# A change to a kernel

A Trainium2 kernel in raw Bass. Each change is traced through the code before it is run; then its result is given, and at the end why.

## The inputs

From the reference program:

~~~python
D_MODEL = 1024
BATCH = 1
SEQ = 256
DEPTH = 2
DEC_BATCH = 8
DEC_SEQ = 8
PAST_LEN = 1024
PAGE_SIZE = 128
H_A = 6
H_B = 6
H_C = 4
N_HEADS_TOT = H_A + H_B + H_C
D_HEAD = D_MODEL // N_HEADS_TOT
D_MIX = N_HEADS_TOT * D_HEAD
D_C = D_HEAD // 2
H_IDX = 8
D_IDX = D_HEAD
TOPK_MAX = 256
DIL_CFG = ((128, 1), (512, 4), (2048, 16))
A_WIN = 2048
N_BUCKETS = 32
MAX_DIST = 128
D_FF = 4 * D_MODEL
Q_BLOCK = 128
DN_ALPHA = (2 * DEPTH) ** 0.25
DN_BETA = (8 * DEPTH) ** -0.25
LN_EPS = 1e-5
PROJ_SIZES = (H_A * D_HEAD, H_A * D_HEAD, H_A * D_HEAD,
              H_B * D_HEAD, H_B * D_HEAD, H_B * D_HEAD,
              H_IDX * D_IDX, D_IDX, H_IDX,
              H_C * 2 * D_C, H_C * 2 * D_C, H_C * 2 * D_C)
N_IN = sum(PROJ_SIZES)
kernel_name = 'hybrid_dilated_dsa_diff_decoder'
~~~

The reference program's inputs, by name, type and shape:

~~~text
x_prompt: float32 [1, 256, 1024]
x_sample: float32 [8, 8, 1024]
cache_a_k: float32 [2, 8, 1024, 6, 64]
cache_a_v: float32 [2, 8, 1024, 6, 64]
cache_b_k: float32 [2, 80, 128, 6, 64]
cache_b_v: float32 [2, 80, 128, 6, 64]
cache_b_ik: float32 [2, 80, 128, 64]
cache_c_k: float32 [2, 80, 128, 4, 2, 32]
cache_c_v: float32 [2, 80, 128, 4, 64]
page_table: int32 [8, 8]
c_prompt: float32 [1, 1024]
c_sample: float32 [8, 1024]
rel_bias: float32 [32, 16]
w_ada_mix: float32 [2, 1024, 3072]
b_ada_mix: float32 [2, 3072]
w_in: float32 [2, 1024, 3656]
lam: float32 [2, 4, 32]
subln_g: float32 [2, 64]
w_o: float32 [2, 1024, 1024]
ln1_g: float32 [2, 1024]
ln1_b: float32 [2, 1024]
w_ada_mlp: float32 [2, 1024, 3072]
b_ada_mlp: float32 [2, 3072]
w_up: float32 [2, 1024, 4096]
w_down: float32 [2, 4096, 1024]
ln2_g: float32 [2, 1024]
ln2_b: float32 [2, 1024]
~~~

## The kernel

This version passes the check below. Parts that the changes do not touch are left out, as marked.

~~~python
import math
from contextlib import ExitStack
import numpy as np
import concourse.bass as bass
from concourse import mybir
F32 = mybir.dt.float32
BF16 = mybir.dt.bfloat16
I32 = mybir.dt.int32
ALU = mybir.AluOpType
ACT = mybir.ActivationFunctionType
AX_X = mybir.AxisListType.X
ds = bass.ds
P = 128
D = 1024
KD = D // P
DEPTH = 2
# ... lines 17 to 20 left out
T = TP + TS
# ... lines 22 to 41 left out
QI, QA, QB, QC, KA, KB, KC, KI, WI = 0, 4, 7, 10, 12, 15, 18, 20, 21
NZ = 22
VA, VB, VC = 0, 384, 768
ADA_T, V_T, FEAT_T, WO_T, UP_T, DOWN_T = 24, 8, 20, 8, 32, 32
RING = 4
V_AT = ADA_T
FEAT_AT = V_AT + V_T
ADA2_AT = FEAT_AT + FEAT_T
WO_AT = ADA2_AT + ADA_T
UP_AT = WO_AT + WO_T
DOWN_AT = UP_AT + UP_T
TILES = DOWN_AT + DOWN_T
AT = {"mix": 0, "v": V_AT, "feat": FEAT_AT, "mlp": ADA2_AT, "wo": WO_AT, "up": UP_AT, "down": DOWN_AT}
def some(kind, l, first, last):
    return [(kind, l, i) for i in range(first, last)]
def weave(dense, ada):
    out, taken = [], 0
    for n, d in enumerate(dense):
        upto = len(ada) // 2 * (n + 1) // len(dense) * 2
        out += [d, *ada[taken:upto]]
        taken = upto
    return out
INDEXED = [QI + i for i in range(4)]
FEATS = [QA, QA + 1, QA + 2, KA, KA + 1, KA + 2, QC, KC]
LATE = [QC + 1, KC + 1, QB, QB + 1, QB + 2, KB, KB + 1, KB + 2]
MADE = INDEXED + [KI, WI] + FEATS + LATE
# ... lines 68 to 76 stand in the diff
    return dense[:1] + weave(dense[1:13], BESIDE[l]) + dense[13:]
START = [2, 1]
DOTS = [{6: 2, 7: 2, 8: 3, 9: 3, 10: 3, 11: 3}, {5: 2, 6: 2, 7: 2, 8: 2, 9: 2, 10: 3, 11: 3}]
def dots_behind(l, n):
    upto = [sum(c for m, c in DOTS[l].items() if m < x) for x in (n, n + 1)]
    return range(*upto)
FIRST = some("mix", 0, 0, 16)
INDEX = [[("feat", l, m) for m in INDEXED] for l in range(DEPTH)]
PROJ = [proj_tiles(l) for l in range(DEPTH)]
# ... lines 86 to 92 stand in the diff
REP = 16
G = 32
RC = 2 * G
A_W = NPG * HA * DH
ROW = 1024
K_AT, CK_AT, CV_AT, V_AT_ = 0, NPG * 384, NPG * 512, NPG * 640
SLOT = NPG * ROW
CHECKED = "every page number was checked where the indexer's keys of the first layer were loaded"
UNITS = 2 * NB
ITEMS = 16
PAGES = NPG * 16
PAIRS = NB // 2
# ... lines 105 to 108 left out
    def __init__(self, sem, per, depth=0, each=1):
        self.sem, self.per, self.each, self.spare = sem, per, each, depth * each
# ... lines 111 to 126 left out
def program(nc, a, out):
    ctx = ExitStack()
    with ctx:
        def sb(name, shape, dt=F32):
            return ctx.enter_context(nc.sbuf_tensor(name, shape, dt))
        def sem(name):
            return ctx.enter_context(nc.semaphore(name))
        xT = sb("xT", [P, KD, T])
        hT = sb("hT", [P, KD, T])
        oT = sb("oT", [P, KD, T])
        zT = sb("zT", [P, NZ, T])
        vp = sb("vp", [P, 2, D])
# ... lines 139 to 154 left out
        onehot = big[0:34, 0:NDIST]
        distb = big[0:H, 2048:2048 + NDIST]
        qs = sb("qs", [P, 2, P])
        qi = sb("qi", [P, PAIRS, 2, HI * NT])
        wall = sb("wall", [P, PAIRS, TS])
        rnew = sb("rnew", [P, PAIRS * NT])
        S = sb("S", [P, 2, L])
        znew = sb("znew", [P, 2 * (TS - NT) + NT])
        ptbuf = sb("ptbuf", [P, 9 * P])
        PT = ptbuf[:, :].rearrange("p (j r) -> p j r", j=9)
        osb = sb("osb", [P, P])
        workbuf = sb("workbuf", [P, L])
# ... lines 167 to 172 stand in the diff
        sel = sb("sel", [P, L], BF16)
        psc = sb("psc", [P, 384])
        psel = sb("psel", [P, 384], BF16)
        adaT = sb("adaT", [P, 2 * DEPTH, 24, NCOND])
        par_all = sb("par_all", [P, DEPTH, NPAR])
        gain = sb("gain", [P, KD, NCOND])
        shift = sb("shift", [P, KD, NCOND])
        sumG = sb("sumG", [P, G])
        sq = sb("sq", [P, 2, T])
        rstd = sb("rstd", [P, T])
        tmp = sq[:, 0, :]
        ident = sb("ident", [P, P])
# ... lines 185 to 207 left out
        nmx = sb("nmx", [P, 2, 4])
        sm = sb("sm", [P, 2, 4])
        rs = sb("rs", [P, 2, 4])
        mxi, nmxi, smi, rsi = (sb(f"{n}i", [P, 4]) for n in ("mx", "nmx", "sm", "rs"))
        psel_at = [TP, 0]
        dist_s = nc.dram_tensor("dist_sample", [H, REP, NDIST], F32, kind="Internal").ap()
        psf = ctx.enter_context(nc.psum_tensor("psf", [P, 8 * 512], F32))
        bank = [psf[:, 512 * i:512 * i + 512] for i in range(8)]
        passed = sem("passed")
        ld_cond = sem("ld_cond")
        ld_first = sem("ld_first")
        ld_x = sem("ld_x")
# ... lines 220 to 225 stand in the diff
        ld_v = [sem(f"ld_v{s}") for s in range(2)]
        ld_ck = [sem(f"ld_ck{s}") for s in range(2)]
        ld_cv = [sem(f"ld_cv{s}") for s in range(2)]
        ld_dist = sem("ld_dist")
        st_dist = sem("st_dist")
        st_a = sem("st_a")
        st_state = sem("st_state")
        st_y = sem("st_y")
        zeroed = sem("zeroed")
        dist_ps = sem("dist_ps")
        dist_sb = sem("dist_sb")
        sig_exp = sem("sig_exp")
# ... lines 238 to 241 left out
        tile_used = sem("tile_used")
# ... lines 243 to 281 left out
        i_tset = Signal(sem("i_tset"), ITEMS)
        i_o = Signal(sem("i_o"), ITEMS, 1)
        i_out = Signal(sem("i_out"), ITEMS, 1)
        gn_sq = Signal(sem("gn_sq"), 2)
        gn_ps = Signal(sem("gn_ps"), 2)
        gn_std = Signal(sem("gn_std"), 2)
        gn_set = Signal(sem("gn_set"), 2)
        res_set = Signal(sem("res_set"), 2 * KD)
        ln_sq = Signal(sem("ln_sq"), 2 * KD)
        ln_acc = Signal(sem("ln_acc"), 2 * (KD - 1), 2)
        ln_mm = Signal(sem("ln_mm"), 2)
        ln_msq = Signal(sem("ln_msq"), 2)
        ln_var = Signal(sem("ln_var"), 2)
# ... lines 295 to 300 stand in the diff
        block = ctx.enter_context(nc.Block())
        first = [(ident[:], a["ident"]), (par_all[:, :, 0:P_NLAM], a["params"]),
                 (relb[0:32, :], a["rel_bias"]), (relb[32:34, :], a["relrows"]), (onehot, a["onehot"]),
                 (S[:, 0, 0:DEPTH * 4 * DC], a["lam"].to_broadcast([P, DEPTH * 4 * DC])), (ismap1[:], a["ismap1"]),
                 (ptab[:], a["page_table"]), (zscale[:], a["zscale"])]
        consts = [(ident16[:], a["ident16"]), (onesd[:], a["onesd"]), (oneshd[:], a["oneshd"]),
                  (rep[:], a["rep"]), (tmask[:], a["tmask"]), (selB[0:TS], a["selB"]),
                  (turnO[3 * G:, 6 * NT:], a["sumC"][0:G, 0:2 * NT]), (cmask[:], a["cmask"]), (smask[:], a["smask"])]
        N_FIRST = 16 * len(first)
        N_CONST = 16 * len(consts)
        N_DIST = 16 * (HA + HB + 2 * HC + P // REP)
        UNIT = [Unit(n) for n in range(UNITS)]
        def used(t):
            return PLACE[t] + 1
        def in_bank(m):
            return bank[(2, 5, 6, 7)[m]]
# ... lines 317 to 326 left out
        def mean_bank(j):
            return bank[(2, 0)[j]]
# ... lines 329 to 337 left out
        def _(sp):
            def load(t):
                kind, l, i = t
                n = PLACE[t]
                if n >= RING:
                    sp.wait_ge(tile_used, n - RING + 1)
                sp.dma_start(ring[:, n % RING].rearrange("p k m -> p (k m)"),
                             a["tiles"][l * TILES + AT[kind] + i]).then_inc(ld_w[n % RING], 16)
            def copy_cache(l, n):
                b, p0 = n // 4, 32 * (n % 4)
                sp.dma_start(out["cache_a"][l * NB + b, p0:p0 + 32, :],
                             a["cache_a"][l * NB + b, p0:p0 + 32, :]).then_inc(st_a, 16)
            def pages(b, why=None):
                sp.sem_inc(passed, 1)
# ... lines 352 to 355 left out
            def load_pages(l, at, pool, w0, dst, signal):
                for j in range(NPG):
                    sp.dma_start(dst[:, j, :], pool[ds(at[j] + l * N_PHYS, 1), :, w0:w0 + dst.shape[2]]
# ... lines 359 to 361 left out
            def load_a(l, u, half, *fours):
                for e in fours:
                    n, at = A_W // 2, (K_AT, V_AT_)[half]
                    sp.dma_start(kv[:, u.s, at + n * e:at + n * e + n],
# ... lines 366 to 373 left out
            def load_bias(n):
                if n < HA + HB:
                    e, h = n // HA, n % HA
                    at = G * (h // 2) + NT * (h % 2)
                    sp.dma_start(sbias[e][at:at + NT, :],
                                 bass.AP(dist_s.tensor, n * row + NT - 1, [[NDIST - 1, NT], [1, L]])).then_inc(ld_dist, 16)
                elif n < HA + HB + 2 * HC:
                    r = n - HA - HB
                    at = 3 * G + r % HC * NT
                    sp.dma_start(sbias[r // HC][at:at + NT, :],
                                 bass.AP(dist_s.tensor, (HA + HB + r // 2) * row + NT - 1, [[NDIST - 1, NT], [1, L]])
                                 ).then_inc(ld_dist, 16)
                else:
                    p0 = REP * (n - HA - HB - 2 * HC)
                    sp.dma_start(pbias[p0:p0 + REP],
                                 bass.AP(dist_s.tensor, DIST0 - P - p0, [[NDIST - 1, REP], [row, H], [1, TP]])
                                 ).then_inc(ld_dist, 16)
            sp.dma_start(cT[:], a["cond"]).then_inc(ld_cond, 16)
            for t in FIRST[:12]:
                load(t)
            sp.dma_start(xT[:], a["x"]).then_inc(ld_x, 16)
# ... lines 395 to 401 stand in the diff
                sp.dma_start(wkibuf[:], a["wki"][l].rearrange("p k m -> p (k m)")).then_inc(ld_wki, 16)
                if l == 0:
                    sp.wait_ge(zeroed, 2)
                    for dst, src in consts:
                        sp.dma_start(dst, src).then_inc(ld_const, 16)
                    sp.wait_ge(ld_first, N_FIRST)
                    for b in range(2):
                        load_ik(l, b)
                at, d, biases = None, 0, 0
                for t in PROJ[l]:
                    load(t)
                    if t[0] == "mix" or t[0] == "mlp":
                        if l == 0 and d > 3 and biases < N_DIST // 16:
                            sp.wait_ge(st_dist, 16)
# ... lines 416 to 421 left out
                    if d in (2, 3):
                        if l == 0 and d == 2:
                            sp.wait_ge(st_dist, 16)
# ... lines 425 to 430 left out
                    if d in (9, 10):
                        if d == 9:
                            sp.wait_ge(sd_ps.sem, sd_ps.done(l, PAIRS - 1))
# ... lines 434 to 442 left out
                for t in MID[l][:RING - 1]:
                    load(t)
# ... lines 445 to 451 left out
                sp.wait_ge(u_s.sem, u_s.done(l, 0))
                load_keys(UNIT[2], at)
                for u in UNIT[:-2]:
                    then, after = UNIT[u.n + 2], UNIT[u.n + 3] if u.n + 3 < UNITS else None
                    at, was = pages(after.b, CHECKED) if after else None, at
                    if after:
                        sp.wait_ge(u_s.sem, u_s.done(l, u.n + 1))
                        load_keys(after, at)
                    if u.n + RING - 1 < len(MID[l]):
                        load(MID[l][u.n + RING - 1])
                    sp.wait_ge(u_o.sem, u_o.done(l, u.n))
# ... lines 463 to 467 left out
                    if u.n >= UNITS - 2 - RING:
                        load(MIXOUT[l][u.n - UNITS + 2 + RING])
                sp.wait_ge(u_o.sem, u_o.done(l, UNITS - 1))
                for m in range(4):
                    sp.dma_start(spare[m].rearrange("p k m -> p (k m)"), a["tiles"][l * TILES + UP_AT + m]
                                 ).then_inc(ld_up[m], 16)
                for t in MIXOUT[l][RING:] + GAP[l]:
                    load(t)
                d = 4
                for t in MLP[l][4:]:
                    load(t)
                    if t[0] == "up" or t[0] == "down":
                        if d == 8:
                            sp.wait_ge(up_ps.sem, up_ps.done(l, 3))
                        if l + 1 < DEPTH and 8 <= d < 56 and d % 6 == 2:
                            load_ik(l + 1, d // 6 - 1)
                        if d % 2 == 1:
                            copy_cache(l, d // 2 - 2)
                        if d == 28:
                            sp.wait_ge(v_set.sem, v_set.done(l, 7))
                            sp.dma_start(out["vs"][l], vs[0:TS, :]).then_inc(st_state, 16)
                        if d == 30:
                            sp.dma_start(out["vp"][l], vp[:]).then_inc(st_state, 16)
# ... lines 491 to 497 stand in the diff
                sp.wait_ge(ln_x.sem, ln_x.done(DEPTH - 1, KD + k))
                sp.dma_start(out["y"][:, k - 1:k + 1, :], xT[:, k - 1:k + 1, :]).then_inc(st_y, 16)
            sp.wait_ge(st_y, KD // 2 * 16)
            sp.wait_ge(st_a, DEPTH * 4 * NB * 16)
            sp.wait_ge(st_state, 48 * DEPTH)
        @block.gpsimd
        def _(pool):
            pool.memset(cz[:], 0.0)
            pool.drain()
            pool.sem_inc(zeroed, 1)
            pool.memset(epsc[:], EPS)
            for t in (qs, qi, wall, sel, selB, turnO, znew, *sbias):
                pool.memset(t[:], 0.0)
            pool.drain()
            pool.sem_inc(zeroed, 1)
            def modulate_sample(scale, add, k):
                hs = hT[:, k, TP:T].rearrange("p (b t) -> p b t", t=NT)
                pool.tensor_tensor(hs, xT[:, k, TP:T].rearrange("p (b t) -> p b t", t=NT),
                                   repeat(scale[:, k, 1:NCOND], NT), ALU.mult)
                pool.drain()
# ... lines 518 to 522 left out
            for l in range(DEPTH):
# ... lines 524 to 529 left out
                for half in range(2):
# ... lines 531 to 535 left out
                    pool.drain()
                pool.sem_inc(qi_set.sem, 1)
                for u in UNIT:
                    pool.wait_ge(z_set.sem, z_set.done(l, MADE_AT[QB + 2 if u.second else QC]))
                    pool.wait_ge(u_s.sem, u_s.free(l, u.n))
                    t0 = TP + NT * u.b
                    for half in range(2):
                        q = slice(64 * half, 64 * half + 64)
                        first = qs[q, u.s, NT * half:NT * half + NT]
                        pool.tensor_copy(bass.AP(first.tensor, first.offset, [list(first.ap[0]), [G, 3], [1, NT]]),
                                         zT[q, u.q:u.q + 3, t0:t0 + NT])
                        pool.drain()
                    for g in range(4):
                        q = slice(32 * g, 32 * g + 32)
                        pool.tensor_copy(qs[q, u.s, 3 * G + NT * g:3 * G + NT * g + NT], zT[q, u.qc, t0:t0 + NT])
                        pool.drain()
                    pool.sem_inc(q_set.sem, 1)
# ... lines 553 to 558 stand in the diff
                act.sem_inc(signal.sem, signal.spare)
            for dst, src in first:
                act.dma_start(dst, src).then_inc(ld_first, 16)
            act.wait_ge(ld_cond, 16)
            act.activation(sgm[:], cT[:], ACT.Exp, scale=-1.0).then_inc(sig_exp, 1)
            act.wait_ge(lam_sum, 1)
            act.activation(ls[:], ls[:], ACT.Exp).then_inc(lam_exp, 1)
            def ada_out(t):
                n = ada_group(t)
                act.wait_ge(tile_used, used(t))
                if n:
                    act.wait_ge(ada_tp, n)
                act.activation(adarow[:], bank[3], ACT.Copy).then_inc(ada_row, 1)
            ada_out(FIRST[3])
            for g in range(1, 4):
                ada_out(FIRST[4 * g + 3])
# ... lines 575 to 580 left out
                                                                 [mybir.EngineType.Activation], min_val=0, max_val=N_PHYS - 1,
                                                                 skip_runtime_bounds_check_because=why)
                return at
            def load_ik(b):
                at = pages(b)
                for j in range(NPG):
                    act.dma_start(ik[b][:, j, :], a["pool_ik"][ds(at[j], 1)].rearrange("o p w -> (o p) w")
                                  ).then_inc(ld_ik[b], 16)
            act.wait_ge(ld_first, N_FIRST)
            load_ik(4)
            load_ik(5)
            act.wait_ge(zeroed, 2)
            for l in range(DEPTH):
# ... lines 594 to 600 stand in the diff
                act.wait_ge(z_ps.sem, z_ps.done(l, 0))
                act.activation(zT[:, KI, :], bank[0][:, 0:T], ACT.Copy).then_inc(z_set.sem, 1)
                act.wait_ge(z_ps.sem, z_ps.done(l, 1))
                act.activation(zT[0:HI, WI, :], bank[1][0:HI, 0:T], ACT.Copy, scale=float(HI) ** -0.5
                               ).then_inc(z_set.sem, 1)
                if l == 0:
                    load_ik(6)
                def dots(n):
                    w = P if n < HI else TP
                    act.wait_ge(pd_ps.sem, pd_ps.done(l, n))
                    act.wait_ge(pd_acc.sem, pd_acc.free(l, n))
                    act.activation(S[:, n % 4 // 2, 256 * (n % 2):256 * (n % 2) + w], bank[5 + n % 2][:, 0:w], ACT.Relu
# ... lines 613 to 635 left out
                for t in PROJ[l]:
                    kind, _, i = t
                    if kind == "mix" or kind == "mlp":
                        if i % 4 == 3:
                            ada_out(t)
                        continue
                    if kind == "feat":
# ... lines 643 to 648 left out
                    if kind == "v" and i % 4 == 3:
                        g = i // 4
                        act.wait_ge(tile_used, used(t))
                        act.activation(vp[:, 0, 512 * g:512 * g + 512], bank[v_bank(g, 0)], ACT.Copy).then_inc(v_set.sem, 1)
                        for h in range(2):
                            act.activation(vs[0:TS, 512 * g + 256 * h:512 * g + 256 * h + 256],
                                           bank[7][TS * h:TS * h + TS, 0:256], ACT.Copy).then_inc(v_set.sem, 1)
                        act.activation(vp[:, 1, 512 * g:512 * g + 512], bank[v_bank(g, 1)], ACT.Copy).then_inc(v_set.sem, 1)
# ... lines 657 to 663 left out
                def turned_unit(u):
                    act.wait_ge(u_tp.sem, u_tp.done(l, u.n))
                    act.wait_ge(u_o.sem, u_o.free(l, u.n))
                    act.activation(PT[0:TS, NPG, :], bank[2][0:TS, 256:384], ACT.Copy).then_inc(u_nset.sem, 1)
                    for e in range(2):
                        ins = act.activation(ptbuf[:, 512 * e:512 * e + 512], bank[3 + e], ACT.Copy)
# ... lines 670 to 677 left out
                def turned_item(n):
# ... lines 679 to 681 left out
                    act.activation(PTi[:, 0:2 * w], bank[7][:, 0:2 * w], ACT.Copy).then_inc(i_tset.sem, 1)
# ... lines 683 to 697 left out
                    for k in slots[1:]:
                        turned_item(k - 1)
                        exp_item(k)
                    if u.n + 1 < len(LATE):
                        feature(LATE[u.n + 1], late_bank(u.n + 1))
                root(0)
                root(1)
                def squares(j, k):
                    act.wait_ge(res_set.sem, res_set.done(l, KD * j + k))
                    act.wait_ge(ln_acc.sem, ln_acc.free(l, (KD - 1) * j + k) if k < KD - 1
                                else ln_acc.done(l, (KD - 1) * j + k - 2))
                    act.activation(sq[:, k % 2, :], xT[:, k, :], ACT.Square).then_inc(ln_sq.sem, 1)
# ... lines 710 to 719 stand in the diff
                            act.activation(hT[:, k, 0:TP], xT[:, k, 0:TP], ACT.Identity, scale=gain[:, k, 0:1],
                                           bias=shift[:, k, 0:1]).then_inc(h_prompt.sem, 1)
                    for k in range(KD):
                        if j == 0 or l + 1 < DEPTH:
                            act.wait_ge(h_prompt.sem, h_prompt.done(l + j, KD * (1 - j) + k))
                            act.wait_ge(h_sample.sem, h_sample.done(l + j, KD * (1 - j) + k))
                        else:
                            act.wait_ge(ln_n.sem, ln_n.done(l, KD * j + k))
                        g = P_LN + 2 * KD * j + k
                        act.activation(xT[:, k, :], xT[:, k, :], ACT.Identity, scale=par_all[:, l, g:g + 1],
                                       bias=par_all[:, l, g + KD:g + KD + 1]).then_inc(ln_x.sem, 1)
                for k in range(KD):
                    squares(0, k)
                norm(0)
                for t in MLP[l]:
                    kind, _, m = t
                    if kind == "up":
                        if m < 4:
                            act.wait_ge(up_ps.sem, up_ps.done(l, m))
                        else:
                            act.wait_ge(tile_used, used(t))
# ... lines 741 to 745 left out
                    elif m % 4 == 3:
                        ada_out(t)
                norm(1)
        @block.tensor
        def _(pe):
# ... lines 751 to 758 left out
            def h_wait(l, j, k):
                pe.wait_ge(h_prompt.sem, h_prompt.done(l, KD * j + k))
                pe.wait_ge(h_sample.sem, h_sample.done(l, KD * j + k))
            def chunk(t, ps, rhs):
# ... lines 763 to 765 left out
                ins.then_inc(tile_used, 1)
            def four_by_chunks(l, j, tiles, to):
                slots = [slot_of(t) for t in tiles]
                for k in range(KD):
                    h_wait(l, j, k)
                    for m in range(4):
                        ins = pe.matmul(to(m)[:, 0:T], ring[:, slots[m], k, :], hT[:, k, :], start=k == 0,
                                        stop=k == KD - 1)
                        if k == KD - 1:
                            ins.then_inc(tile_used, 1)
            def ada_tile(t):
                n, i = ada_group(t), t[2] % 4
                if i == 0 and n:
                    pe.wait_ge(ada_row, n)
                s = slot_of(t)
                for kk in range(2):
                    c = 2 * i + kk
                    g = c % 4
                    ins = pe.matmul(bank[3][G * g:G * g + G, :], cz[:, c, :], wide(s, kk), start=c < 4, stop=c >= 4)
                ins.then_inc(tile_used, 1)
                return n if i == 3 else None
            def ada_turn(n):
                pe.wait_ge(ada_row, n + 1)
                if n:
                    pe.wait_ge(ada_set, n)
                for q in range(4):
                    ins = pe.matmul(bank[4][:, G * q:G * q + G], adarow[:, P * q:P * q + P], sumG[:], start=True,
                                    stop=True)
                ins.then_inc(ada_tp, 1)
            def sums(l, j):
                pe.wait_ge(ln_acc.sem, ln_acc.done(l, (KD - 1) * (j + 1) - 1))
                pe.matmul(mean_bank(j)[:, 0:T], onesd[:], acc[:, 0, :], start=True, stop=False)
                pe.matmul(square_bank(j)[:, 0:T], onesd[:], acc[:, 1, :], start=True, stop=False)
                pe.wait_ge(res_set.sem, res_set.done(l, KD * j + KD - 1))
                pe.matmul(mean_bank(j)[:, 0:T], onesd[:], xT[:, KD - 1, :], start=False, stop=True)
                pe.wait_ge(ln_sq.sem, ln_sq.done(l, KD * j + KD - 1))
                pe.matmul(square_bank(j)[:, 0:T], onesd[:], sq[:, (KD - 1) % 2, :], start=False, stop=True
                          ).then_inc(ln_mm.sem, 1)
            pe.wait_ge(silu_done, 1)
            for n, t in enumerate(FIRST):
                ada_tile(t)
                if n == 3:
                    pe.wait_ge(ld_first, N_FIRST)
                    for c, (u0, u1) in enumerate(((0, 512), (512, 1024), (1024, NDIST))):
                        pe.matmul(bank[c][0:H, 0:u1 - u0], relb[:], big[0:34, u0:u1], start=True, stop=True
                                  ).then_inc(dist_ps, 1)
                    pe.wait_ge(sum_set, 1)
                if n >= 4 and n % 4 == 0:
                    ada_turn(n // 4 - 1)
# ... lines 815 to 821 stand in the diff
                        ins = pe.matmul(bank[c % 2][0:m, 0:T], wki[:, k, P * (c - KI):P * (c - KI) + m], hT[:, k, :],
                                        start=k == 0, stop=k == KD - 1)
                    ins.then_inc(z_ps.sem, 1)
                def prompt_dots(n):
                    qt, h = n // HI, n % HI
                    w = P if qt == 0 else TP
                    q = slice(64 * (h % 2), 64 * (h % 2) + 64)
                    pe.wait_ge(pd_relu.sem, pd_relu.free(l, n))
                    pe.matmul(bank[5 + n % 2][:, 0:w], zT[q, QI + h // 2, P * qt:P * qt + P], zT[q, KI, 0:w],
                              start=True, stop=True).then_inc(pd_ps.sem, 1)
                def pair_dots(i):
                    for b in (2 * i, 2 * i + 1):
                        pe.wait_ge(ld_ik[b], PAGES * l + PAGES)
# ... lines 835 to 839 left out
                    pe.drain()
                    pe.sem_inc(sd_ps.sem, 1)
                def pair_sums(i):
# ... lines 843 to 848 left out
                    pe.drain()
                    pe.sem_inc(sc_ps.sem, 1)
                def beside(n):
# ... lines 852 to 867 left out
                    if d == 0:
# ... lines 869 to 873 left out
                        pe.drain()
# ... lines 875 to 953 left out
                def item_logits(n):
# ... lines 955 to 958 left out
                    for m in range(maps):
                        if m == 2:
                            pe.drain()
# ... lines 962 to 986 left out
                def item_outputs(n):
                    qt, g, w, maps = item(n)
                    pe.wait_ge(i_tset.sem, i_tset.done(l, n))
                    for kt in range(w // P):
                        ins = pe.matmul(bank[7][:, 0:2 * P], vp[:, kt, P * g:P * g + P],
                                        PTi[:, 2 * P * kt:2 * P * kt + 2 * P], start=kt == 0, stop=kt == w // P - 1)
                    ins.then_inc(i_o.sem, 1)
                def mix_out(m, *ks):
                    s = slot_of(MIXOUT[l][m])
                    for k in ks:
                        ins = pe.matmul(wo_bank(m)[:, 0:T], ring[:, s, k, :], oT[:, AT_O[k], :], start=k == 0, stop=k == KD - 1)
# ... lines 998 to 1002 left out
                for t in PROJ[l]:
                    kind, _, i = t
                    if kind == "mix" or kind == "mlp":
                        n = ada_tile(t)
                        turned = n if n is not None else turned
                        continue
                    if kind == "feat":
# ... lines 1010 to 1013 left out
                        chunk(t, bank[made % 2], hT)
                    else:
# ... lines 1016 to 1023 left out
                        for kk in range(2):
                            first, last = s + kk == 0, s == 3 and kk == 1
                            for h in range(2):
                                pe.matmul(bank[7][TS * h:TS * h + TS, 0:256], hT[:, 2 * s + kk, TP:T],
                                          wide(slot, kk)[:, 256 * h:256 * h + 256], start=first, stop=last)
                            for tt in range(2):
                                ins = pe.matmul(bank[v_bank(g, tt)], hT[:, 2 * s + kk, P * tt:P * tt + P],
                                                wide(slot, kk), start=first, stop=last)
                        ins.then_inc(tile_used, 1)
                    beside(made)
                    made += 1
                    if turned is not None:
                        ada_turn(turned)
# ... lines 1037 to 1039 left out
                chunk(MID[l][0], late_bank(0), hT)
                for u in UNIT[:-1]:
# ... lines 1042 to 1050 left out
                    if u.n + 1 < len(LATE):
                        pe.wait_ge(i_logit.sem, i_logit.done(l, slots[0]))
                        chunk(MID[l][u.n + 1], late_bank(u.n + 1), hT)
# ... lines 1054 to 1079 left out
                for m in range(4):
                    mix_out(m, 6, 7).then_inc(tile_used, 1)
                for m in range(4, KD):
                    pe.wait_ge(res_set.sem, res_set.done(l, m - 4))
                    mix_out(m, *range(KD)).then_inc(tile_used, 1)
                sums(l, 0)
                for t in GAP[l]:
                    n = ada_tile(t)
                if GAP[l]:
                    ada_turn(n)
                for m in range(4):
                    pe.wait_ge(ld_up[m], 16 * l + 16)
                for k in range(KD):
                    h_wait(l, 1, k)
                    for m in range(4):
                        ins = pe.matmul(up_bank(m)[:, 0:T], spare[m][:, k, :], hT[:, k, :], start=k == 0, stop=k == KD - 1)
# ... lines 1096 to 1098 left out
                for t in MLP[l][4:]:
                    kind, _, i = t
                    if kind == "up":
                        pe.wait_ge(up_relu.sem, up_relu.free(l, i))
                        chunk(t, up_bank(i), hT)
                    elif kind == "down":
# ... lines 1105 to 1109 left out
                        s = slot_of(t)
                        for k in range(KD):
                            ins = pe.matmul(bank[6 + m % 2][:, 0:T], ring[:, s, k, :], uT[:, KD * q + k, :],
                                            start=q + k == 0, stop=q == 3 and k == KD - 1)
                        ins.then_inc(tile_used, 1)
                    else:
                        n = ada_tile(t)
                        turned = n if n is not None else turned
                        continue
                    if turned is not None:
                        ada_turn(turned)
                        turned = None
# ... lines 1122 to 1127 stand in the diff
                dve.sem_inc(signal.sem, signal.spare)
            dve.wait_ge(sig_exp, 1)
            dve.tensor_scalar(sgm[:], sgm[:], 1.0, None, ALU.add)
            dve.drain()
            dve.reciprocal(sgm[:], sgm[:])
            dve.drain()
            dve.wait_ge(zeroed, 1)
            dve.tensor_tensor(cz[:, :, 0:NCOND], cT[:], sgm[:], ALU.mult).then_inc(silu_done, 1)
            dve.wait_ge(ld_first, N_FIRST)
            dve.tensor_tensor(sumG[:], ident[:, 0:G], ident[:, G:2 * G], ALU.add)
            dve.tensor_tensor(lp.rearrange("p (l e) d -> p l e d", e=2), lamb[:, :, 0::2, :], lamb[:, :, 1::2, :],
                              ALU.mult)
            dve.drain()
            dve.tensor_tensor(sumG[:], sumG[:], ident[:, 2 * G:3 * G], ALU.add)
            dve.tensor_reduce(ls[:], lp, AX_X, ALU.add).then_inc(lam_sum, 1)
            dve.drain()
            dve.tensor_tensor(sumG[:], sumG[:], ident[:, 3 * G:4 * G], ALU.add).then_inc(sum_set, 1)
            for c, (u0, u1) in enumerate(((0, 512), (512, 1024), (1024, NDIST))):
# ... lines 1146 to 1148 left out
            for l in range(DEPTH):
                nlam = par_all[:, l, P_NLAM:P_NLAM + 1]
                dve.tensor_tensor(nlam, ls[:, 2 * l + 1:2 * l + 2], ls[:, 2 * l:2 * l + 1], ALU.subtract)
                dve.drain()
# ... lines 1153 to 1155 left out
                dve.drain()
                dve.scalar_tensor_tensor(par_all[:, l, P_COEF:P_COEF + 1], nlam, ismap1[:, 0:1], ismap1[:, 1:2],
                                         ALU.mult, ALU.add)
                dve.drain()
# ... lines 1160 to 1163 left out
            def ada_add(t):
                kind, l, i = t
                j, q = (1 if kind == "mlp" else 0), i // 4
                dve.wait_ge(ada_tp, ada_group(t) + 1)
                to = adaT[:, 2 * l + j, 4 * q:4 * q + 4, :]
                ps = bank[4][:, 0:4 * G].rearrange("p (c n) -> p c n", n=G)[:, :, 0:NCOND]
                b0 = P_ADA + 24 * j + 4 * q
                bias = repeat(par_all[:, l, b0:b0 + 4], NCOND)
                if q < 2:
                    ins = dve.tensor_tensor(to, ps, bias, ALU.add)
                else:
                    ins = dve.scalar_tensor_tensor(to, ps, 1.0, bias, ALU.add, ALU.add)
                ins.then_inc(ada_set, 1)
            for g in range(4):
                ada_add(FIRST[4 * g + 3])
            def residual(l, j, m):
                ps, x = (wo_bank(m) if j == 0 else bank[6 + m % 2]), xT[:, m, :]
# ... lines 1181 to 1184 left out
                dve.drain()
# ... lines 1186 to 1188 left out
                dve.drain()
                if m:
                    dve.tensor_tensor(acc[:, 0, :], x if m > 1 else xT[:, 0, :], acc[:, 0, :] if m > 1 else x, ALU.add)
                dve.wait_ge(ln_sq.sem, ln_sq.done(l, KD * j + m))
                if m == 0:
                    dve.tensor_copy(acc[:, 1, :], sq[:, 0, :]).then_inc(ln_acc.sem, 1)
                else:
                    dve.tensor_tensor(acc[:, 1, :], acc[:, 1, :], sq[:, m % 2, :], ALU.add).then_inc(ln_acc.sem, 1)
            def gains(l, j):
                at = P_LN + 2 * KD * j
                ada = adaT[:, 2 * l + 1, :, :] if j == 0 else adaT[:, 2 * l + 2, :, :]
                dve.tensor_tensor(gain[:], ada[:, KD:2 * KD, :], repeat(par_all[:, l, at:at + KD], NCOND), ALU.mult)
                dve.tensor_tensor(shift[:], ada[:, KD:2 * KD, :], repeat(par_all[:, l, at + KD:at + 2 * KD], NCOND),
                                  ALU.mult)
                dve.drain()
                dve.tensor_tensor(shift[:], shift[:], ada[:, 0:KD, :], ALU.add)
# ... lines 1205 to 1231 stand in the diff
                dve.match_replace(work, m8[0:TS, 0, :], work, TAKEN)
                dve.drain()
            for l in range(DEPTH):
                if l == 0:
                    dve.drain()
                    dve.wait_ge(ld_x, 16)
                    for k in range(KD):
                        dve.tensor_scalar(hT[:, k, 0:TP], xT[:, k, 0:TP], adaT[:, 0, KD + k, 0:1], adaT[:, 0, k, 0:1],
                                          ALU.mult, ALU.add).then_inc(h_prompt.sem, 1)
                    dve.wait_ge(ld_const, N_CONST)
                dve.wait_ge(wi_ps.sem, wi_ps.done(l, 0))
                dve.tensor_copy(wiq[:].rearrange("p a b -> p (a b)"), bank[7][:, 0:2 * HI])
# ... lines 1244 to 1251 left out
                dve.drain()
                def weigh(n):
# ... lines 1254 to 1260 left out
                    dve.drain()
                blocks = [(psel_at[0], P), (psel_at[1], TP)]
                def prompt_take8():
                    for e, (at, w) in enumerate(blocks):
                        dve.max(m8[:, e, :], psc[:, at:at + w])
                    dve.drain()
                    for e, (at, w) in enumerate(blocks):
                        dve.match_replace(psc[:, at:at + w], m8[:, e, :], psc[:, at:at + w], TAKEN)
                    dve.drain()
                def read_logits(u):
# ... lines 1271 to 1275 left out
                    dve.drain()
                    dve.tensor_scalar(nmx[:, u.s, 0:1], mx[:, u.s, 0:1], -1.0, None, ALU.mult).then_inc(u_logit.sem, 1)
                turned, made, taken = None, 0, 0
                for t in PROJ[l]:
                    kind, _, i = t
                    if kind == "mix" or kind == "mlp":
                        turned = t if i % 4 == 3 else turned
                        continue
                    if made == START[l] + PAIRS:
# ... lines 1285 to 1289 left out
                        dve.drain()
                    for k in dots_behind(l, made):
                        weigh(k)
                    if turned is not None:
                        ada_add(turned)
# ... lines 1295 to 1303 left out
                def read_outputs(u):
                    dve.wait_ge(u_o.sem, u_o.done(l, u.n))
                    dve.tensor_tensor(rs[:, u.s, 0:1], sm[:, u.s, 0:1], sm[:, u.s, 1:2], ALU.add)
                    dve.drain()
                    dve.reciprocal(rs[:, u.s, 0:1], rs[:, u.s, 0:1])
                    dve.drain()
                    dve.tensor_scalar(osb[:], bank[3][:, 0:P], rs[:, u.s, 0:1], par_all[:, l, P_COEF:P_COEF + 1],
                                      ALU.mult, ALU.mult).then_inc(u_oset.sem, 1)
                def place_outputs(u):
                    dve.wait_ge(u_ot.sem, u_ot.done(l, u.n))
                    t0 = TP + NT * u.b
                    for half in range(2):
                        q = slice(64 * half, 64 * half + 64)
                        first = bank[3][q, P + NT * half:P + NT * half + NT]
                        ins = dve.tensor_copy(oT[q, u.o:u.o + 4, t0:t0 + NT],
                                              bass.AP(first.tensor, first.offset, [list(first.ap[0]), [2 * NT, 4], [1, NT]]))
                    ins.then_inc(u_out.sem, 1)
                def item_read(n):
# ... lines 1322 to 1331 left out
                    dve.drain()
                    dve.tensor_scalar(nmxi[:, 0:maps], mxi[:, 0:maps], -1.0, None, ALU.mult).then_inc(i_logit.sem, 1)
                def item_scale(n):
# ... lines 1335 to 1337 left out
                    dve.drain()
# ... lines 1339 to 1345 left out
                def item_out(n):
                    qt, g, w, maps = item(n)
                    dve.wait_ge(i_o.sem, i_o.done(l, n))
                    for e in range(2):
                        q = slice(64 * e, 64 * e + 64)
                        ins = dve.tensor_copy(oT[q, AT_O[g], P * qt:P * qt + P], bank[7][q, P * e:P * e + P])
                    ins.then_inc(i_out.sem, 1)
                def head_squares(c):
                    o = oT[:, 3 + 4 * c, :]
                    dve.tensor_tensor(sq[:, c, :], o, o, ALU.mult).then_inc(gn_sq.sem, 1)
                def head_norm(c):
                    o = oT[:, 3 + 4 * c, :]
                    dve.wait_ge(gn_std.sem, gn_std.done(l, c))
                    dve.reciprocal(sq[:, c, :], sq[:, c, :])
                    dve.drain()
# ... lines 1361 to 1391 left out
                dve.drain()
# ... lines 1393 to 1396 left out
                dve.drain()
# ... lines 1398 to 1403 left out
                for m in range(KD):
                    dve.wait_ge(tile_used, used(MIXOUT[l][m]))
                    residual(l, 0, m)
                norm(l, 0)
                if GAP[l]:
                    ada_add(GAP[l][3])
                turned = None
                for t in MLP[l]:
# ... lines 1412 to 1415 left out
                    elif kind == "down":
                        if i == 3:
                            dve.wait_ge(ln_x.sem, ln_x.done(l, KD - 1))
                        if i == 4 * KD - 1 and l + 1 < DEPTH:
                            gains(l, 1)
                        if i % 4 == 3:
                            dve.wait_ge(tile_used, used(t))
                            residual(l, 1, i // 4)
                    else:
                        turned = t if i % 4 == 3 else turned
                        continue
                    if turned is not None:
                        ada_add(turned)
                        turned = None
# ... lines 1430 to 1435 stand in the diff
    if n < exact:
        return n
    return min(exact + int(math.log(n / exact) / math.log(far / exact) * (n_buckets - exact)), n_buckets - 1)
def constants():
    dist = DIST0 - np.arange(NDIST)
    onehot = np.zeros((34, NDIST), np.float32)
    onehot[[bucket(d) for d in dist], np.arange(NDIST)] = 1
    held = np.zeros(NDIST)
    for win, dil in ((128, 1), (512, 4), (2048, 16)):
        held += (dist >= 0) & (dist <= win) & (dist % dil == 0)
    onehot[32] = np.where(held > 0, np.log(np.maximum(held, 1)), FAR)
    onehot[33] = np.where(dist >= 0, 0, FAR)
# ... lines 1448 to 1476 left out
def kernel(**inputs):
# ... lines 1478 to 1487 left out
    tiles, wki = [], []
    for l in range(DEPTH):
        part = {n: v["w_in"][l][:, at[n]:at[n] + s] for n, s in zip(names, sizes)}
        tiles += [wide(v["w_ada_mix"][l]),
# ... lines 1492 to 1509 left out
    arrays = {
        "x": xs.reshape(T, KD, P).transpose(2, 1, 0), "cond": cond.reshape(NCOND, KD, P).transpose(2, 1, 0),
        "rel_bias": v["rel_bias"], "lam": v["lam"].reshape(1, -1), "page_table": v["page_table"].reshape(1, -1),
        "params": params, "tiles": np.concatenate(tiles), "wki": np.stack(wki),
# ... lines 1514 to 1519 left out
    shapes = {"y": (P, KD, T), "z": (DEPTH, P, KI + 1 - KA, T), "vp": (DEPTH, P, 2, D), "vs": (DEPTH, TS, D),
              "cache_a": (DEPTH * NB, P, 2 * A_W)}
    nc = bacc.Bacc("TRN2", target_bir_lowering=False, num_devices=1, dynamic_dma_scratch_size=1024)
    ins, feeds = {}, {}
# ... lines 1524 to 1526 left out
        ins[name] = nc.dram_tensor(f"in_{name}", x.shape, mybir.dt.from_np(x.dtype), kind="ExternalInput").ap()
# ... lines 1528 to 1534 left out
    vpr = got["vp"].transpose(0, 2, 1, 3).reshape(DEPTH, TP, D)
# ... lines 1536 to 1549 left out
~~~

## The check

Each version is built for the chip and then run in the instruction-level simulator with its race detector on. The run must end, and the outputs must be finite and agree with the reference within bounds. A version can fail by a data race, a semaphore race, a deadlock, NaN or inf, wrong values, a read of memory that it has not written, or a refusal by the build. The simulator fills memory that was never written with NaN and refuses most reads of bytes that still belong to an earlier tile. The race detector takes semaphore waits and drains, with what follows from them, as order. Queue order serves between TensorE's matmuls and transposes, except in the row-tile case below; on another engine it does not order a compute instruction's write after an earlier compute instruction's read, whatever the distance. It also counts as data races, when nothing orders them, two engines on one PSUM bank and 32-partition quadrant, reads included; two matmuls from different row tiles of one tiling mode into one bank and quadrant; and two Pool instructions in which different Q7 cores both read or both write the same 16 partitions, the cores being counted from each operand's start partition. A wait on an engine's compute instruction covers its earlier compute instructions. Most reads of SBUF or PSUM bytes last written under another tensor's name are refused, padding included.

## Change 1, to the kernel above

~~~diff
--- before.py
+++ after.py
@@ -68,9 +68,10 @@
 MADE_AT = {m: n for n, m in enumerate(MADE)}
 BESIDE = [(some("mix", 0, 16, ADA_T) if l == 0 else []) + some("mlp", l, 0, 16) for l in range(DEPTH)]
 GAP = [some("mlp", l, 16, 20) for l in range(DEPTH)]
+GAP2 = [some("mix", l + 1, 20, ADA_T) if l + 1 < DEPTH else [] for l in range(DEPTH)]
 def mlp_tiles(l):
     dense = some("up", l, 0, UP_T) + some("down", l, 0, DOWN_T)
-    mix = some("mix", l + 1, 0, ADA_T) if l + 1 < DEPTH else []
+    mix = some("mix", l + 1, 0, 20) if l + 1 < DEPTH else []
     return dense[:4] + weave(dense[4:8], some("mlp", l, 20, ADA_T)) + weave(dense[8:60], mix) + dense[60:]
 def proj_tiles(l):
     dense = [("feat", l, m) for m in FEATS] + some("v", l, 0, V_T)
@@ -86,7 +87,8 @@
 MID = [[("feat", l, m) for m in LATE] for l in range(DEPTH)]
 MIXOUT = [some("wo", l, 0, WO_T) for l in range(DEPTH)]
 MLP = [mlp_tiles(l) for l in range(DEPTH)]
-STREAM = FIRST + [t for l in range(DEPTH) for t in (*INDEX[l], *PROJ[l], *MID[l], *MIXOUT[l], *GAP[l], *MLP[l][4:])]
+STREAM = FIRST + [t for l in range(DEPTH) for t in (*(INDEX[l] if l == 0 else []), *PROJ[l], *MID[l], *MIXOUT[l], *GAP[l],
+                                                    *MLP[l][4:], *GAP2[l])]
 PLACE = {t: n for n, t in enumerate(STREAM)}
 DIST0 = L - 1
 NDIST = DIST0 + P
@@ -167,6 +169,9 @@
         work = workbuf[0:TS, :]
         spare = [big[:, FF // P * T + KD * P * m:FF // P * T + KD * P * (m + 1)].rearrange("p (k m) -> p k m", k=KD)
                  for m in range(4)]
+        index = [x.rearrange("p (k m) -> p k m", k=KD)
+                 for whole in (oT[:, :, :].rearrange("p k t -> p (k t)"), vp[:, :, :].rearrange("p e d -> p (e d)"))
+                 for x in (whole[:, 0:KD * P], whole[:, KD * P:2 * KD * P])]
         ik = [x[:, 0:PAST].rearrange("p (j w) -> p j w", j=NPG)
               for x in (*(big[:, FF // P * T + PAST * s:FF // P * T + PAST * s + PAST] for s in range(6)),
                         workbuf, ptbuf)]
@@ -220,6 +225,7 @@
         ld_const = sem("ld_const")
         ld_w = [sem(f"ld_w{s}") for s in range(RING)]
         ld_up = [sem(f"ld_up{m}") for m in range(4)]
+        ld_index = [sem(f"ld_index{m}") for m in range(4)]
         ld_wki = sem("ld_wki")
         ld_ik = [sem(f"ld_ik{b}") for b in range(NB)]
         ld_k = [sem(f"ld_k{s}") for s in range(2)]
@@ -295,6 +301,9 @@
         ln_std = Signal(sem("ln_std"), 2)
         ln_n = Signal(sem("ln_n"), 2 * KD)
         ln_x = Signal(sem("ln_x"), 2 * KD, 1)
+        index_ps = sem("index_ps")
+        ln_mean = sem("ln_mean")
+        ln_less = sem("ln_less")
         up_ps = Signal(sem("up_ps"), 4)
         up_relu = Signal(sem("up_relu"), FF // P, 2)
         up_set = Signal(sem("up_set"), FF // P, 2)
@@ -395,7 +404,7 @@
             for t in FIRST[12:]:
                 load(t)
             for l in range(DEPTH):
-                for n, t in enumerate(INDEX[l]):
+                for t in INDEX[l] if l == 0 else []:
                     load(t)
                 if l:
                     sp.wait_ge(ln_n.sem, ln_n.done(l - 1, 2 * KD - 1))
@@ -491,7 +500,15 @@
                         if d == 34:
                             sp.wait_ge(z_set.sem, z_set.done(l, NZ - 1))
                             sp.dma_start(out["z"][l], zT[:, KA:KI + 1, :]).then_inc(st_state, 16)
+                        if l + 1 < DEPTH and d in (48, 50, 52, 54):
+                            if d == 52:
+                                sp.wait_ge(st_state, 48 * l + 48)
+                            m = d // 2 - 24
+                            sp.dma_start(index[m].rearrange("p k m -> p (k m)"),
+                                         a["tiles"][(l + 1) * TILES + FEAT_AT + INDEXED[m]]).then_inc(ld_index[m], 16)
                         d += 1
+                for t in GAP2[l]:
+                    load(t)
                 for n in range(4 * NB - 2, 4 * NB):
                     copy_cache(l, n)
             for k in range(1, KD, 2):
@@ -553,6 +570,9 @@
                 for k in range(KD):
                     pool.wait_ge(ln_n.sem, ln_n.done(l, k))
                     modulate_sample(gain, shift, k)
+            pool.wait_ge(ln_mean, 1)
+            for k in range(4, KD):
+                pool.tensor_tensor(xT[:, k, :], xT[:, k, :], hT[:, 0, :], ALU.subtract).then_inc(ln_less, 1)
         @block.scalar
         def _(act):
             for signal in (z_set, pd_relu, sd_relu, u_tset, up_relu, ln_x):
@@ -594,7 +614,10 @@
                 if l:
                     act.wait_ge(st_state, 48 * l)
                 def feature(m, ps):
-                    act.wait_ge(tile_used, used(("feat", l, m)))
+                    if l and m in INDEXED:
+                        act.wait_ge(index_ps, 4 * l - 4 + INDEXED.index(m) + 1)
+                    else:
+                        act.wait_ge(tile_used, used(("feat", l, m)))
                     act.activation(zT[:, m, :], ps[:, 0:T], ACT.Copy, scale=zscale[:, m:m + 1]).then_inc(z_set.sem, 1)
                 for m in INDEXED:
                     feature(m, in_bank(m - QI))
@@ -710,10 +733,14 @@
                 def norm(j):
                     act.wait_ge(ln_mm.sem, ln_mm.done(l, j))
                     act.activation(rstd[:], mean_bank(j)[:, 0:T], ACT.Square).then_inc(ln_msq.sem, 1)
+                    if j == 1 and l + 1 == DEPTH:
+                        act.activation(hT[:, 0, :], mean_bank(j)[:, 0:T], ACT.Copy).then_inc(ln_mean, 1)
                     act.wait_ge(ln_var.sem, ln_var.done(l, j))
                     act.activation(rstd[:], rstd[:], ACT.Sqrt, bias=epsc[:]).then_inc(ln_std.sem, 1)
                     if j == 0 and GAP[l]:
                         ada_out(GAP[l][3])
+                    if j == 1 and GAP2[l]:
+                        ada_out(GAP2[l][3])
                     if j == 0 or l + 1 < DEPTH:
                         for k in range(KD):
                             act.wait_ge(ln_n.sem, ln_n.done(l, KD * j + k))
@@ -815,7 +842,17 @@
             ada_turn(3)
             pe.wait_ge(zeroed, 2)
             for l in range(DEPTH):
-                four_by_chunks(l, 0, INDEX[l], in_bank)
+                if l == 0:
+                    four_by_chunks(l, 0, INDEX[l], in_bank)
+                else:
+                    for m in range(4):
+                        pe.wait_ge(ld_index[m], 16 * l)
+                    for k in range(KD):
+                        h_wait(l, 0, k)
+                        for m in range(4):
+                            ins = pe.matmul(in_bank(m)[:, 0:T], index[m][:, k, :], hT[:, k, :], start=k == 0, stop=k == KD - 1)
+                            if k == KD - 1:
+                                ins.then_inc(index_ps, 1)
                 pe.wait_ge(ld_wki, 16 * l + 16)
                 for c, m in ((KI, P), (WI, HI)):
                     for k in range(KD):
@@ -1122,6 +1159,10 @@
                 if turned is not None:
                     ada_turn(turned)
                 sums(l, 1)
+                for t in GAP2[l]:
+                    n = ada_tile(t)
+                if GAP2[l]:
+                    ada_turn(n)
         @block.vector
         def _(dve):
             for signal in (pd_acc, u_logit, u_out, i_logit, i_out, up_set, ln_acc):
@@ -1205,27 +1246,38 @@
                 dve.drain()
             def norm(l, j):
                 def less_mean(*ks):
+                    mean = hT[:, 0, :] if j == 1 and l + 1 == DEPTH else mean_bank(j)[:, 0:T]
                     for k in ks:
-                        dve.tensor_tensor(xT[:, k, :], xT[:, k, :], mean_bank(j)[:, 0:T], ALU.subtract)
+                        dve.tensor_tensor(xT[:, k, :], xT[:, k, :], mean, ALU.subtract)
                 def scaled(*ks):
                     for k in ks:
                         dve.tensor_tensor(xT[:, k, :], xT[:, k, :], rstd[:], ALU.mult).then_inc(ln_n.sem, 1)
                 dve.wait_ge(ln_msq.sem, ln_msq.done(l, j))
                 dve.tensor_tensor(rstd[:], square_bank(j)[:, 0:T], rstd[:], ALU.subtract).then_inc(ln_var.sem, 1)
+                if j == 1 and l + 1 == DEPTH:
+                    dve.wait_ge(ln_mean, 1)
                 less_mean(0, 1)
                 dve.wait_ge(ln_std.sem, ln_std.done(l, j))
                 dve.reciprocal(rstd[:], rstd[:])
+                dve.drain()
+                scaled(0)
                 less_mean(2)
-                dve.drain()
-                scaled(0, 1)
-                less_mean(3, 4)
-                scaled(2)
-                dve.drain()
-                scaled(3)
-                less_mean(5, 6, 7)
-                scaled(4)
-                dve.drain()
-                scaled(5, 6, 7)
+                scaled(1)
+                if l + 1 < DEPTH or j == 0:
+                    less_mean(3, 4)
+                    dve.drain()
+                    scaled(2, 3)
+                    less_mean(5, 6, 7)
+                    scaled(4)
+                    dve.drain()
+                    scaled(5, 6, 7)
+                else:
+                    less_mean(3)
+                    dve.drain()
+                    scaled(2, 3)
+                    for k in range(4, KD):
+                        dve.wait_ge(ln_less, k - 3)
+                        scaled(k)
             def take8():
                 dve.max(m8[0:TS, 0, :], work)
                 dve.drain()
@@ -1430,6 +1482,8 @@
                 if turned is not None:
                     ada_add(turned)
                 norm(l, 1)
+                if GAP2[l]:
+                    ada_add(GAP2[l][3])
 def bucket(dist):
     exact, n_buckets, far = 16, 32, 128
     n = max(dist, 0)
~~~

### Trace

1. Hunks in order.
 - GAP2 holds mix tiles 20..23 of layer 1; `mix` in the MLP weave shrinks to 0..19.
 - STREAM drops INDEX[1] and appends GAP2[l]; this moves PLACE and the ring slots.
 - `index` is four views of [128, 8, 128], two over oT and two over vp.
 - New semaphores: ld_index (4), index_ps, ln_mean, ln_less.
 - SP skips INDEX[1], adds index DMAs at d = 48, 50, 52, 54, and loads GAP2.
 - Pool subtracts the mean from xT 4..7 at the end.
 - ACT waits index_ps for the layer 1 index features, copies the mean bank into hT[:, 0] in the last norm, and calls ada_out for GAP2.
 - PE adds layer 1 index matmuls from `index`, and GAP2 ada tiles after `sums(l, 1)`.
 - DVE reorders the norm, waits for ln_mean and ln_less, and adds ada_add for GAP2.

2. Sizes. T is 256 + 64 = 320, so oT has 8*320 = 2560 floats a partition and the views take 0..1024 and 1024..2048. vp has 2*1024 = 2048, which its two views fill exactly. `index[m][:, k, :]` is [128, 128], the shape of `ring[:, s, k, :]`. The source row is `(l + 1) * TILES + FEAT_AT + INDEXED[m]`, which equals `l * TILES + AT["feat"] + i` for layer 1. Data and layout match, and SBUF does not grow.

3. Can the DMA into oT at d = 48 overtake readers of layer 0? The readers are the mix_out matmuls. At d = 8 SP waits `up_ps.done(l, 3)`, incremented by PE after its four first up groups, behind all mix_out in the queue. DVE's head work on oT comes before norm(l, 0), whose result h_wait needs. Ordered. The unseen buffer lines might place another view in oT; `acc` at least is written while mix_out m = 4..7 still reads oT, so it cannot sit among the read bytes.

4. Can the DMA into vp at d = 52 meet the state store? Layer 0 issues three stores on st_state, at d = 28, 30 and 34, 48 in all. `sp.wait_ge(st_state, 48 * l + 48)` asks for the full total, so no partial mix of increments satisfies it. m = d//2 - 24 gives 0, 1, 2, 3, and vp is first touched at d = 52. PE's vp reads precede up_ps.

5. Layer 1 read side. `pe.wait_ge(ld_index[m], 16 * l)` is 16, one DMA on each semaphore, full count. PE reads bytes written under oT and vp, the same tensor names. Later overwrites: ACT writes vp only after `tile_used` of a v tile, and DVE writes oT after i_o or u_ot, all behind these matmuls on PE. Safe.

6. index_ps. PE increments at k = 7 for m = 0, 1, 2, 3; ACT waits 4*1 - 4 + idx + 1 = 1, 2, 3, 4. TensorE completes matmuls in order, so value m + 1 means bank in_bank(m) is complete. tile_used is not raised by them, and STREAM lacks them, so the two counts agree.

7. Weave. Twenty ada tiles over 52 dense ones: upto = 10*(n+1)//52*2; trip 0 gives 0, trip 25 gives 10, trip 51 gives 20. None is lost. Group five ends with tile 19; GAP2 is one full group of four after it. The body of ada_group is left out; its uses require numbering by stream order, and groups still stand in ascending order.

8. Does GAP2 deadlock? SP loads its four tiles after MLP, each needing the tile four places earlier, and before the layer 1 wait on ln_n. PE runs sums, waits ada_row = n (ACT's ada_out of mix 19, issued before norm(1)), runs four tiles, then waits ada_row n + 1. ACT reaches that ada_out after ln_var, which DVE sends from PE's sums. DVE's norm needs only ln_std from ACT, sent before ada_out, then `ada_add` waits ada_tp. PE's ada_set = n comes from DVE's earlier ada_add, before norm. No cycle.

9. Banks in GAP2: 3 and 4. mean_bank(1) is bank 0. square_bank is left out. Is it 3 or 4 for j = 1? It cannot be 2, 5, 6 or 7 comfortably, since layer 1 index matmuls use these after the first h chunk; bank 4 would already have met DVE's final ada_add at the sums. Bank 3 is not excluded by a printed line, so some doubt remains. Bank 3 reuse by ada is held by ada_row, bank 4 by ada_set.

10. gains(0, 1) reads adaT chunks 0..15; GAP2 fills 20..23, the gate. That gate is first needed by layer 1's residual, after this ada_add in DVE's queue and many drains.

11. DVE norm order. less_mean(0, 1), reciprocal, drain, scaled(0), less_mean(2), scaled(1): inputs 0, 1 and rstd are drained. Then less_mean(3, 4), drain, scaled(2, 3), less_mean(5, 6, 7), scaled(4) (4 was drained), drain, scaled(5, 6, 7). Every read follows a drain. The last norm: less_mean(3), drain, scaled(2, 3), also good.

12. ACT's Copy to hT[:, 0, :]. Readers of hT were PE's up matmuls; ACT has waited ln_mm.done(1, 1), PE's last sums. Pool's sample writes into hT were ordered into PE by h_sample. DVE and Pool both wait ln_mean = 1. ACT reads bank 0 while DVE reads the square bank; two widths of 320 cannot share 512 columns, so these banks differ. DVE no longer reads bank 0 here.

13. Pool on xT 4..7. Earlier DVE writes and acc reads reach PE through ln_acc and res_set, then ln_mm, ACT, ln_mean. ACT's squares precede the Copy on ACT. PE's read of xT[7] precedes ln_mm. DVE touches only 0..3 until `dve.wait_ge(ln_less, k - 3)`, 1..4 for k = 4..7. All Pool operands start at partition 0, so each Q7 core stays on its own partitions; fp32 SBUF operands are legal there. Each k is subtracted once.

14. SP in layer 1 loses INDEX loads ahead of wki. The wait on ln_n.done(0, 15) still stands before wki, and it follows all of layer 0's PE work, so later buffer loads keep their order.

15. Weighing: no fault followed to an end. The riskiest new access is the DMA into vp under the state store, closed by `sp.wait_ge(st_state, 48 * l + 48)`; the remaining doubt is the unseen square_bank and other unseen uses of oT. The forecast is that the version passes.

Verdict before the run: it passes the check (chance of passing: 85 in 100).

### Result

The version passed the check. It also gave the right result on a Trainium2 chip.

## Why change 1 passed

A near version failed with a data race:

~~~text
PsumBankConflict: PSUM bank conflict (core 0): DVE READ(psf) and the earlier Activation READ(psf) both use PSUM bank 0, partitions 0-31, and nothing orders them: the earlier instruction is Activation instruction #726 and engine DVE is only synchronized with Activation instructions through #725.
Prior Instruction I-9294 : ACT Activation out=[dt.float32@hT_set:[[2560, 128], [1, 320]]] in=[dt.float32@psf_set:[[4096, 128], [1, 320]], 0, 1, 0] func=ActivationFunctionType.Copy  update:S[ln_mean]++1
[cut]
~~~

From that version to this one:

~~~diff
--- before.py
+++ after.py
@@ -1247,6 +1247,7 @@
             def norm(l, j):
                 def less_mean(*ks):
+                    mean = hT[:, 0, :] if j == 1 and l + 1 == DEPTH else mean_bank(j)[:, 0:T]
                     for k in ks:
-                        dve.tensor_tensor(xT[:, k, :], xT[:, k, :], mean_bank(j)[:, 0:T], ALU.subtract)
+                        dve.tensor_tensor(xT[:, k, :], xT[:, k, :], mean, ALU.subtract)
                 def scaled(*ks):
                     for k in ks:
@@ -1254,4 +1255,6 @@
                 dve.wait_ge(ln_msq.sem, ln_msq.done(l, j))
                 dve.tensor_tensor(rstd[:], square_bank(j)[:, 0:T], rstd[:], ALU.subtract).then_inc(ln_var.sem, 1)
+                if j == 1 and l + 1 == DEPTH:
+                    dve.wait_ge(ln_mean, 1)
                 less_mean(0, 1)
                 dve.wait_ge(ln_std.sem, ln_std.done(l, j))
~~~

In the last norm ACT issues `act.activation(hT[:, 0, :], mean_bank(j)[:, 0:T], ACT.Copy)` after the Square that raises `ln_msq`. `mean_bank(1)` is bank 0. DVE waits only for `ln_msq` and then runs on, so it is ordered behind the Square and not behind the Copy.

The near version let `less_mean` read `mean_bank(j)` there. Its message says DVE was synchronized with Activation through #725, while the Copy that updates `ln_mean` was #726. Both are reads of bank 0; #725 is likely the Square, and the DVE read likely the first subtraction. The rule is in the message, the check and the PSUM page: two engines in one bank and quadrant conflict, reads included.

Two edits remove it. `mean = hT[:, 0, :] if j == 1 and l + 1 == DEPTH` moves DVE's subtractions off bank 0, and `dve.wait_ge(ln_mean, 1)` makes that copy complete before it is read. The wait alone would also order a bank 0 read after the Copy; the new operand alone would read hT unordered (neither not-both variant was run). Pool waits for the same `ln_mean`, subtracts from SBUF only, and hands xT 4..7 back through `ln_less` values 1..4. For the other norms no Copy exists, so `ln_msq` still covers DVE's reads of the mean bank (bank 2 for j = 0, bank 0 for j = 1).

The trace in hindsight. The forecast was right. Step 12 decided it: "DVE and Pool both wait ln_mean = 1" and "DVE no longer reads bank 0 here". Step 15 ranked the vp DMA as riskiest instead, whose closing line is sound.

Step 14 is false in "it follows all of layer 0's PE work": ln_n needs only `sums(l, 1)`, while the GAP2 matmuls and `ada_turn(n)` come after it. Step 9 is false in excluding banks 2, 5, 6, 7 "since layer 1 index matmuls use these": those matmuls follow `h_wait`, hence DVE's read of the square bank. Step 8 is inexact in "DVE's norm needs only ln_std from ACT": it waits for `ln_msq` as well, which ACT also raises before that `ada_out`, so the absence of a cycle stands.

Steps 3, 7 and 9 rested partly on left-out lines (uses of oT, `ada_group`, `square_bank`). The passing run settles that, in the simulator, no conflict arises from them; the separate chip run gave the right result.

To carry over. When a second read of a PSUM bank is added after the instruction whose semaphore released another engine, check that the other engine's next access to that bank and quadrant waits for the new read too, or moves to an SBUF copy guarded by the copy's own semaphore.
